# A change to a kernel

A Trainium2 kernel in raw Bass. Each change is traced through the code before it is run; then its result is given, and at the end why.

## The inputs

From the reference program:

~~~python
D_MODEL = 1024
BATCH = 1
SEQ = 256
DEPTH = 2
HEAD_DIM = 64
MIX_WIDTH = D_MODEL
FOX_HEADS = MIX_WIDTH // (4 * HEAD_DIM)
MOBA_HEADS = MIX_WIDTH // (4 * HEAD_DIM)
RWKV_HEADS = MIX_WIDTH // (2 * HEAD_DIM)
FOX_WIDTH = FOX_HEADS * HEAD_DIM
MOBA_WIDTH = MOBA_HEADS * HEAD_DIM
RWKV_WIDTH = RWKV_HEADS * HEAD_DIM
RWKV_DECAY_LORA = 64
RWKV_ICLR_LORA = 64
RWKV_GATE_LORA = 160
RWKV_GN_EPS = 64e-5
FOX_IN = 3 * FOX_WIDTH + FOX_HEADS
MOBA_IN = 3 * MOBA_WIDTH
RWKV_IN = 3 * RWKV_WIDTH + RWKV_DECAY_LORA + RWKV_ICLR_LORA + RWKV_GATE_LORA
IN_WIDTH = FOX_IN + MOBA_IN + RWKV_IN
FOX_QBLOCK = 128
MOBA_BLOCK = 256
MOBA_TOPK = 3
MOBA_QCHUNK = 32
ROPE_THETA = 500000.0
ROPE_DIM = HEAD_DIM // 4
FFN_DIM = 2816
MEM_LEN = 256
XATTN_HEADS = 4
XATTN_HEAD_DIM = 128
XATTN_WIDTH = XATTN_HEADS * XATTN_HEAD_DIM
NORM_EPS = 1e-6
CONV_WIDTH = 512
CONV_KSIZE = 3
ATTN_HEADS = 8
ATTN_WIDTH = ATTN_HEADS * HEAD_DIM
IDX_HEADS = 8
IDX_DIM = 64
INDEX_TOPK = 256
Q_BLOCK = 128
def setup_inputs(seed=0):
    out = dict(first_inputs(seed))
    for name, value in second_inputs(seed + 1).items():
        if name != "x":
            out[name + "_2"] = value
    return out
def setup_inputs(seed=0):
    import zlib
    import numpy as np
    out = dict(_drawn_inputs(seed))
    spreads = {}
    factors = {'ffn1_norm': 2.978,
     'fox_q_gain': 8.0,
     'fox_k_gain': 8.0,
     'moba_q_gain': 8.0,
     'moba_k_gain': 8.0,
     'rwkv_k_k': 4.614,
     'rwkv_ln_w': 4.202,
     'rwkv_ln_b': 3.519,
     'xattn_norm': 8.0,
     'xattn_mem_norm': 8.0,
     'xattn_q_gain': 8.0,
     'xattn_k_gain': 8.0,
     'ffn2_norm': 3.615,
     'q_norm_g_2': 29.268,
     'k_norm_g_2': 32.713,
     'norm_g_2': 2.811,
     'pool_scale_2': 8.0}
    for name, (base, spread) in spreads.items():
        noise = np.random.default_rng([zlib.crc32(name.encode()), seed]).standard_normal(out[name].shape)
        drawn = base * np.exp(spread * noise) if base else spread * noise
        out[name] = __import__('jax').numpy.asarray(drawn.astype(out[name].dtype))
    for name, factor in factors.items():
        out[name] = (out[name] * factor).astype(out[name].dtype)
    return out
~~~

## The kernel

This version passes the check below. Parts that the changes do not touch are left out, as marked.

~~~python
import numpy as np
import concourse.bass as bass
from concourse import mybir
F32 = mybir.dt.float32
F32R = mybir.dt.float32r
BF16 = mybir.dt.bfloat16
I32 = mybir.dt.int32
ACT = mybir.ActivationFunctionType
ALU = mybir.AluOpType
AX = mybir.AxisListType.X
P = 128
S = 256
NT = S // P
# ... lines 14 to 18 left out
ZR = 1824
HD = 64
# ... lines 21 to 28 left out
STREAM = UNITS + RING
assert UNITS1 % RING == 0 and UNITS2 % RING == 0
EPS = 1e-6
GN_EPS = 64e-5
NEG = -1e30
TAKEN = -3e38
ZQ, ZK, ZV, ZF, ZN = ZR, ZR + 512, ZR + 1024, ZR + 1536, ZR + 1540
PC = {n: 512 * i for i, n in enumerate(["q", "k", "v", "iq", "ik"])}
PC["iw"] = PC["ik"] + 64
# ... lines 38 to 44 stand in the diff
R_FB = ZR + 512 * 9
R_N = R_FB + 4
PW_NORM, PW_CONV, PW_N = 0, 8, 20
Q_GQ, Q_GK, Q_PS, Q_N = 0, 512, 1024, 1536
def constants():
    s = np.arange(P)[:, None]
    t = np.arange(P)[None, :]
    same = (s // 64) == (t // 64)
    c = {}
    c["ident"] = (s == t)
# ... lines 55 to 67 stand in the diff
    for g, w in enumerate((2, 4, 8, 16)):
        for q in range(S):
            lo = max(0, q - w + 1)
            band[g, lo:q + 1, q] = 1.0 / min(q + 1, w)
        band[g] -= np.eye(S)
    c["band"] = band.reshape(4, NT, P, S).transpose(2, 0, 1, 3).reshape(P, -1)
    inv = (500000.0 ** (-np.arange(0, 16, 2) / 16.0)).astype(np.float32)
    c["inv"] = np.repeat(inv[None, :], P, 0)
    inv2 = np.float32(1.0) / (10000.0 ** (np.arange(0, 64, 2) / 64.0)).astype(np.float32)
    ang = (np.arange(S, dtype=np.float32)[:, None] * inv2[None, :]).astype(np.float32).astype(np.float64)
# ... lines 78 to 88 left out
class Token:
    def __init__(self, sem, val):
        self.sem, self.val = sem, val
class Engine:
# ... lines 93 to 95 left out
    def wait(self, *toks):
        for t in toks:
            if t is None:
                continue
            if isinstance(t, (list, tuple)):
                self.wait(*t)
            elif not isinstance(t.val, int):
                self.e.wait_ge(t.sem, t.val)
            elif self.seen.get(id(t.sem), 0) < t.val:
                self.seen[id(t.sem)] = t.val
                self.e.wait_ge(t.sem, t.val)
    def done(self, ins):
        self.n += 1
        ins.then_inc(self.sem, 1)
        return Token(self.sem, self.n)
class Program:
# ... lines 112 to 117 left out
        self.last_v = None
# ... lines 119 to 136 left out
        self.SM = sb("small", [P, 512], F32)
# ... lines 138 to 140 left out
        self.PS = nc.alloc_psum_tensor("ps", [P, 8 * 512], F32)
# ... lines 142 to 146 left out
    def V(self, method, *args, after=(), **kw):
        self.dve.wait(self.last_v, *after)
        self.last_v = self.dve.done(method(*args, **kw))
        return self.last_v
    def A(self, out, in_, func, after=(), **kw):
        self.act.wait(*after)
        return self.act.done(self.act.e.activation(out, in_, func, **kw))
    def bank(self, b, n=512, nb=1):
        return self.PS[:, b * 512:b * 512 + (n if nb == 1 else nb * 512)]
    def mem(self, *shape):
        n = int(np.prod(shape))
        v = self.arena[:, self.top:self.top + n]
        self.top += n
        assert self.top <= self.arena_n, (self.top, self.arena_n)
        if len(shape) == 1:
            return v
        names = "abcd"[:len(shape)]
        return v.rearrange(f"p ({' '.join(names)}) -> p {' '.join(names)}", **dict(zip(names, shape)))
    def c(self, name):
        o, n = COFF[name]
        return self.C[:, o:o + n]
    def event(self, name, val):
        return Token(self.ev[name], val)
    def split_next(self):
# ... lines 171 to 173 left out
        use = self.scope_use + m // RING
        self.act.e.wait_ge(self.s_load[i], use * 16 + 16)
        self.act.e.wait_ge(self.s_mm, n + 1)
        self.act.e.activation(self.whi[i][:, :, :], self.raw[i][:, :, :], ACT.Copy).then_inc(self.s_hi, 1)
        self.dve.e.wait_ge(self.s_hi, n + 1)
        self.dve.e.tensor_tensor(self.wlo[i][:, :, :], self.raw[i][:, :, :], self.whi[i][:, :, :].bitcast(F32),
                                 ALU.subtract).then_inc(self.s_lo, 1)
    def products(self, jobs, ahi, alo, after=()):
# ... lines 182 to 205 left out
    def gemm_steps(self, banks, nk, kt0=0, width=512, toks=None, after=(), first=True):
# ... lines 207 to 213 left out
    def rstd(self, out, ss, n, eps, tok):
        self.dve.wait(tok)
        t = self.dve.done(self.dve.e.tensor_scalar(out, ss, 1.0 / n, eps, ALU.mult, ALU.add))
        return self.power(out, t)
# ... lines 218 to 221 left out
    def turn(self, cols, banks, gain=None, kt0=0, ready=None):
        toks, left = [None] * kt0, {}
        for k, src in enumerate(cols):
            b = banks[k % len(banks)]
            self.pe.wait(ready[k] if isinstance(ready, list) else ready, left.get(b))
# ... lines 227 to 243 left out
    def norm_turn(self, src, gain, banks, halves, slot=0, junk=None):
        toks = self.turn([[src[:, t, k * P:(k + 1) * P] for t in range(NT)] for k in range(8)], banks, gain,
                         ready=[halves[k // 4] for k in range(8)])
        rs, ss = (self.SM[:, o:o + NT] for o in (72 + 4 * slot, 74 + 4 * slot))
# ... lines 248 to 260 left out
    def project(self, nk, toks, after=()):
# ... lines 262 to 266 left out
    def ffn_in(self, j, toks=None):
        after = [] if toks else [self.event("h_ready", 2 * j)]
# ... lines 269 to 275 left out
        for t in range(NT):
# ... lines 277 to 280 left out
            self.dve.e.scalar_tensor_tensor(self.H[:, t, :], self.bank(4 + t)[:, 256:512], self.rs[0][t],
                                            self.SG[:, t, :], ALU.mult, ALU.mult).then_inc(self.ev["h_ready"], 1)
    def ffn_turn(self, j, first=False):
# ... lines 284 to 291 left out
        for kk in range(2):
            self.act.wait(self.event("h_turned", 2 * j + (kk + 1)))
            self.act.e.activation(self.HHI[:, kk, :], self.bank(6 + kk, S), ACT.Copy).then_inc(self.ev["ht_hi"], 1)
            self.dve.wait(self.event("ht_hi", 2 * j + (kk + 1)))
            self.dve.e.tensor_tensor(self.HLO[:, kk, :], self.bank(6 + kk, S), self.HHI[:, kk, :].bitcast(F32),
                                     ALU.subtract).then_inc(self.ev["ht_lo"], 1)
    def ffn_out(self, j):
        toks = []
# ... lines 300 to 316 left out
    def ffn(self, gain, jb, halves):
        toks = self.norm_turn(self.X, gain, [6, 7, 0, 1, 2, 3], halves)
        self.ffn_in(jb, toks)
        self.pe.wait(toks)
        for b in range(4):
            self.pe.e.matmul(self.bank(b), self.zero[:, 0:P], self.zero[:, :], start=True, stop=False,
                             skip_group_check=True)
# ... lines 324 to 331 left out
        toks = self.ffn_out(jb + NJ - 1)
        return [self.add_half(h, [h, 2 + h], 0.5, toks[h]) for h in range(2)]
    def column_group(self, dst, g, col, width, banks, before, toks=(), func=None):
        tok = yield from self.gemm_steps(
            banks, 8, width=width, after=[*toks, self.event("z_act", before + 2), self.event("z_dve", before + 2)])
        cols = slice(col, col + width) if isinstance(col, int) else bass.ds(col, width)
        self.act.wait(tok)
        self.act.e.activation(dst[:, 0, cols], self.bank(banks[0], width), func or ACT.Copy,
                              scale=self.rs[0][0]).then_inc(self.ev["z_act"], 1)
        if func is None:
            self.dve.wait(tok)
            self.dve.e.tensor_scalar(dst[:, 1, cols], self.bank(banks[1], width), self.rs[0][1], None,
                                     ALU.mult).then_inc(self.ev["z_dve"], 1)
        else:
            self.act.e.activation(dst[:, 1, cols], self.bank(banks[1], width), func,
# ... lines 347 to 355 left out
            for u in range(2):
                g = i * 2 + u
                self.drain(self.column_group(dst, g, g * 512, 512, [2 * u, 2 * u + 1], g - 1))
        self.loop(count, 8, body)
        return [self.event("z_act", 2 * count + 2), self.event("z_dve", 2 * count + 2)]
    def weave(self, *threads, pace=(1.0, 1.0)):
        clocks = [[0.0, n, t] for n, t in enumerate(threads)]
        while clocks:
            now = min(clocks, key=lambda c: (c[0], c[1]))
# ... lines 365 to 371 stand in the diff
        e.wait(ready)
        x3 = x.rearrange("p (h d) -> p h d", h=nh)
        t = e.done(e.e.tensor_tensor(tmp, x, x, ALU.mult))
        e.wait(t)
        t = e.done(e.e.tensor_reduce(sm, tmp.rearrange("p (h d) -> p h d", h=nh), AX, ALU.add))
        t = self.rstd(sm, sm, hd, EPS, t)
        yield 1.5 + nh * hd / 500
        e.wait(t)
        t = e.done(e.e.tensor_tensor(x3, x3, sm.unsqueeze(2).to_broadcast([P, nh, hd]), ALU.mult))
# ... lines 381 to 384 left out
    def rope(self, x, nh, half, cos, sin, tmp, ready):
        e = self.dve
        e.wait(ready)
        x1, x2 = x[:, :, 0:half], x[:, :, half:2 * half]
        cb, sb = (a.unsqueeze(1).to_broadcast([P, nh, half]) for a in (cos, sin))
        v = tmp[:, 0:3 * nh * half].rearrange("p (a h d) -> p a h d", a=3, h=nh)
# ... lines 391 to 395 left out
        e.e.tensor_tensor(x1, x1, v[:, 0], ALU.subtract)
        return e.done(e.e.tensor_tensor(x2, v[:, 2], v[:, 1], ALU.add))
    def turn_plain(self, dst, src, n, b, ready, gain=None, free=None, on=None):
        self.pe.wait(ready, free)
        for k in range(n):
            ins = self.pe.e.transpose(self.bank(b)[:, k * P:(k + 1) * P], src[:, k * P:(k + 1) * P], self.c("ident"))
        tp = self.pe.done(ins)
        e = on or self.act
        e.wait(tp)
        v = self.bank(b, n * P).rearrange("p (k c) -> p k c", k=n)
        if e is self.act:
            return e.done(e.e.activation(dst, v, ACT.Copy, scale=gain if gain is not None else 1.0))
        if gain is not None:
            return e.done(e.e.tensor_scalar(dst, v, gain, None, ALU.mult))
        return e.done(e.e.tensor_copy(dst, v))
    def softmax_pv(self, nh, hd, SB, nk, v_of, out, PT, tok, free, banks_t, bank_o, res):
        dve, act, pe = self.dve, self.act, self.pe
        mx, sm = self.SM[:, 32:32 + nh], self.SM[:, 48:48 + nh]
# ... lines 414 to 428 left out
        left, ready = {}, {}
        for g in range(0, len(todo), per):
            b = banks_t[(g // per) % len(banks_t)]
            part = todo[g:g + per]
            pe.wait(te[part[-1][0]], left.get(b), free)
# ... lines 434 to 446 left out
        for h in range(nh):
            for k in range(nkt):
                pe.wait(ready[h, k])
# ... lines 450 to 454 left out
        tp = pe.done(ins)
        dve.wait(tp, tr)
        o3 = self.bank(bank_o, nh * hd).rearrange("p (h d) -> p h d", h=nh)
        self.last_v = dve.done(dve.e.tensor_tensor(out.rearrange("p (h d) -> p h d", h=nh), o3,
                                                   sm.unsqueeze(2).to_broadcast([P, nh, hd]), ALU.mult))
        res[:] = [self.last_v, tp]
        yield 0.8
    def load(self, name, dst, src):
        assert name not in self.loaded
        self.loaded[name] = True
        self.nc.scalar.dma_start(dst, src).then_inc(self.dma[name], 16)
        return Token(self.dma[name], self.layer_no * 16 + (self.dma_base[name] + 16))
    def attention(self, par, rows, t_z, banks):
        Z = self.Z
# ... lines 469 to 471 left out
        QT, KT, SB, PT = self.mem(2, S), self.mem(2, S), self.mem(4, S), self.mem(8 * P)
        for t_ in range(NT):
# ... lines 474 to 477 left out
        tmp = SB.rearrange("p h k -> p (h k)")
# ... lines 479 to 487 left out
        self.V(v.scalar_tensor_tensor, LF, f, 0.0, ab, ALU.min, ALU.subtract, after=[t])
# ... lines 489 to 492 left out
        for t_ in range(NT):
# ... lines 494 to 508 left out
        free = None
        for fox in (True, False):
# ... lines 511 to 525 left out
            for qt in range(NT):
                nk = P * (qt + 1)
                qs = slice(qt * P, (qt + 1) * P)
                pe.wait(tq, t_lf, free, self.last_v)
                for h in range(4):
                    hp, po = h // 2, HD * (h % 2)
                    out = self.bank((even, odd)[h % 2])[:, hp * S:hp * S + nk]
                    ins = pe.e.matmul(out, QT[po:po + HD, hp, qs], KT[po:po + HD, hp, 0:nk], start=True, stop=not fox,
                                      skip_group_check=True)
                    if fox:
                        for st in range(qt + 1):
                            cum = self.c("cum")[:, st * S:(st + 1) * S]
                            pe.e.matmul(out, cum[:, qs], LF[:, st, h:h + 1].to_broadcast([P, nk]), start=False,
                                        stop=False, skip_group_check=True)
                            ins = pe.e.matmul(out, LN[:, st, h:h + 1].to_broadcast([P, P]), cum[:, 0:nk],
                                              start=False, stop=st == qt, skip_group_check=True)
# ... lines 542 to 544 left out
                for g in range(2):
                    ps = self.bank((even, odd)[g]).rearrange("p (s k) -> p s k", s=2)
                    dst = SB[:, g::2, :]
                    mask = self.c("causal").unsqueeze(1).to_broadcast([P, 2, P])
                    t_s = self.V(v.scalar_tensor_tensor, dst[:, :, nk - P:nk], ps[:, :, nk - P:nk], scale, mask,
                                 ALU.mult, ALU.add, after=[tp, free])
                    if qt:
                        t_s = self.V(v.tensor_scalar, dst[:, :, 0:P], ps[:, :, 0:P], scale, None, ALU.mult)
                yield 1
                res = []
                yield from self.softmax_pv(4, HD, SB[:, :, 0:nk], nk,
                                           lambda h, k: Z[:, k, ZV + off + h * HD:ZV + off + (h + 1) * HD],
                                           Z[:, qt, ZQ + off:ZQ + off + 256], PT, t_s, free, [bt, odd], even, res)
                self.t_att, free = res
    def rwkv(self, par, rows, lora, t_z, banks, base):
        Z, act, pe = self.Z, self.act, self.pe
# ... lines 561 to 585 stand in the diff
        t = self.V(v.memset, ZS[0:1, :], 0.0, after=[t_z])
# ... lines 587 to 607 stand in the diff
            pe.wait(ta, t0)
            for i, w in enumerate((128, 128, 32)):
                ins = pe.e.transpose(self.bank(B0)[0:w, i * P:(i + 1) * P], L[:, i * P:i * P + w], self.c("ident"))
            tp = pe.done(ins)
            self.A(LT[:, 0:2, :], self.bank(B0, 256).rearrange("p (k c) -> p k c", k=2), ACT.Copy, after=[tp])
            ta = self.A(LT[0:32, 2, :], self.bank(B0)[0:32, 256:384], ACT.Copy)
            yield 2.5
            pe.wait(ta, lora)
            W = self.LORA
            pe.e.matmul(self.bank(B1), LT[0:64, 0, :], W[0:64, 0, :], start=True, stop=True)
            pe.e.matmul(self.bank(B2), LT[64:128, 0, :], W[64:128, 0, :], start=True, stop=True)
            pe.e.matmul(self.bank(B3), LT[:, 1, :], W[:, 1, :], start=True, stop=False)
            tp = pe.done(pe.e.matmul(self.bank(B3), LT[0:32, 2, :], W[0:32, 2, :], start=False, stop=True))
            yield 3.5
            self.V(v.tensor_tensor, T1, self.bank(B1), rows[:, R_W0:R_W0 + 512], ALU.add, after=[tp])
# ... lines 623 to 629 stand in the diff
            pe.wait(t_ld)
            tp = pe.done(pe.e.matmul(self.bank(B1), self.c("cum64"), T1, start=True, stop=True))
            for hp in range(4):
                ins = pe.e.matmul(self.bank(B2)[:, 2 * hp:2 * hp + 2], T1[:, hp * P:(hp + 1) * P], self.c("ones64"),
                                  start=True, stop=True, skip_group_check=True)
            tw = pe.done(ins)
            t_cx = self.V(v.tensor_tensor, T4, self.bank(B1), T1, ALU.subtract, after=[tp])
            self.A(T2, self.bank(B1), ACT.Exp, after=[tp, t_cx])
            self.A(T3, self.bank(B1), ACT.Exp, scale=-1.0)
# ... lines 639 to 645 stand in the diff
            t = self.power(sm, t)
# ... lines 647 to 656 stand in the diff
            self.V(v.tensor_tensor, T7, T7, T5, ALU.mult)
# ... lines 658 to 755 stand in the diff
                    pe.e.matmul(self.bank(B2)[:, cols], T3[co, cols], U[co, cols], start=True, stop=False,
# ... lines 757 to 788 stand in the diff
        K, VV = self.mem(NT, 512), self.mem(NT, 512)
        MEM = self.arena[:, self.top - 2048:self.top].rearrange("p (t d) -> p t d", t=NT)
        kt = self.KT.rearrange("p h k -> p (h k)")
        self.VV = VV
        act.wait(self.t_att)
        t_mem = self.load("d_mem", MEM, self.a["mem"].rearrange("(t p) d -> p t d", p=P))
        yield 4
        toks = self.norm_turn(MEM, pv[:, PV_MEM:PV_MEM + 8], banks, [t_mem, t_mem], slot=1, junk=kt)
        rs = self.rs[1]
        yield 6
        b = banks[:2]
        tok = yield from self.gemm_steps(b, 8, toks=toks, after=[toks])
        t_k = [self.A(K[:, t, :], self.bank(b[t]), ACT.Copy, after=[tok, self.t_rs[1]], scale=rs[t])
               for t in range(NT)][-1]
        tok = yield from self.gemm_steps(b, 8, after=[t_k])
        self.t_v = [self.A(VV[:, t, :], self.bank(b[t]), ACT.Copy, after=[tok], scale=rs[t]) for t in range(NT)][-1]
        self.t_kt = []
        tmp, sm = self.Z[:, 0, ZK:ZK + 512], self.SM[:, 116:120]
        for t_ in range(NT):
            self.last_v = t = yield from self.head_norm(K[:, t_, :], 4, P, tmp, sm, [t_k, self.last_v])
            yield 1
            self.t_kt.append(self.turn_plain(self.KT[:, :, t_ * P:(t_ + 1) * P], K[:, t_, :], 4, banks[2], t,
                                             gain=pv[:, PV_XK:PV_XK + 1], free=self.t_kt[-1:]))
    def cross_attention(self, halves):
# ... lines 813 to 817 left out
        QT, tmp = self.mem(4, S), self.mem(512)
        SB, PT, O = self.mem(4, S), self.mem(8 * P), self.mem(NT, 512)
        sm = self.SM[:, 0:4]
        toks = self.norm_turn(self.X, pv[:, PV_X:PV_X + 8], [4, 5, 6, 7], halves)
# ... lines 822 to 825 left out
        for t_ in range(NT):
            t = self.drain(self.head_norm(Q[:, t_, :], 4, P, tmp, sm, [t_q[t_], *toks, self.last_v]))
# ... lines 828 to 830 left out
        free = None
        for qt in range(NT):
            pe.wait(tq, self.t_kt, free)
            for h in range(4):
                ins = pe.e.matmul(self.bank(6 + h // 2)[:, (h % 2) * S:(h % 2 + 1) * S],
                                  QT[:, h, qt * P:(qt + 1) * P], self.KT[:, h, :], start=True, stop=True,
                                  skip_group_check=True)
# ... lines 838 to 843 left out
            free = res[1]
        toks = self.turn([[O[:, t, k * P:(k + 1) * P] for t in range(NT)] for k in range(4)], [4, 5, 6, 7],
                         ready=self.last_v)
        self.top = mark
        return self.project(4, toks, after=[self.last_v])
    def block1(self):
        a = self.a
        self.top = 0
        self.XN, self.H, self.SG = self.mem(NT, D), self.mem(NT, 256), self.mem(NT, 256)
        rows, self.LORA, pv, self.Z = self.mem(R_N), self.mem(3, 512), self.mem(48), self.mem(NT, ZN)
        self.PV = pv
        fixed = self.top
        def sources(first):
            return [[self.Z[:, t, first + k * P:first + (k + 1) * P] for t in range(NT)] for k in range(4)]
        def side(par, t_rows, toks, mark):
            widths = [512, 512, ZN - 6 * 512]
            for n, w in enumerate(widths):
                g = 4 + n
                t_z = yield from self.column_group(self.Z, g, 512 * g, w, [0, 1], g)
            yield from self.attention(t_rows, rows, t_z, [0, 1, 2])
            self.top = mark
            yield from self.memory_kv(par, [0, 1, 2])
            self.t_turned = self.turn(sources(ZQ), [2], ready=(self.t_att, self.t_kt))
            yield 3
            yield from self.gemm_steps([0, 1], 4, toks=self.t_turned, after=[self.t_v])
        def layer(l):
            par = self.load("d_par", pv[:, 0:PV_N], a["pv1"][bass.ds(l, 1)].rearrange("a p n -> p (a n)"))
            t_rows = self.load("d_rows", rows, a["rows1"][bass.ds(l, 1)].rearrange("a b n -> (a b) n").to_broadcast(
                [P, R_N]))
            lora = self.load("d_lora", self.LORA, a["lora"][bass.ds(l, 1)].rearrange("a k p n -> p (a k) n"))
            halves = self.ffn(pv[:, PV_FFN1:PV_FFN1 + 8], 0, [par, par])
            toks = self.norm_turn(self.X, pv[:, PV_MIX:PV_MIX + 8], [4, 5, 6, 7], halves)
# ... lines 876 to 882 stand in the diff
            for h in range(2):
                tok = self.gemm([2 * h, 2 * h + 1], 4, kt0=4, toks=toks, first=False)
                halves.append(self.add_half(h, [2 * h, 2 * h + 1], 1.0, tok))
            self.top = fixed
            halves = self.cross_attention(halves)
            self.ffn(pv[:, PV_FFN2:PV_FFN2 + 8], NJ, halves)
        self.layers(UNITS1, layer)
    def layers(self, per, layer):
        base = self.done_units
# ... lines 892 to 895 left out
        with self.nc.Fori(0, DEPTH, engines=self.compute) as l:
            for e in self.engines:
                e.n, e.seen = 0, {}
            self.last_v = None
# ... lines 900 to 911 left out
        self.last_v = None
    def block2(self):
# ... lines 914 to 917 left out
        self.XN = self.mem(NT, D)
        Pm, rows, PW, pv, band = self.mem(NT, PN), self.mem(Q_N), self.mem(4, P), self.mem(24), self.mem(4, NT, S)
# ... lines 920 to 928 left out
        def conv_and_pool(ready, par, t_rows, t_pw, b):
            left = None
            for g2 in range(2):
                pe.wait(ready["pu"], t_band, left)
# ... lines 933 to 941 left out
            for t in range(NT):
                pe.wait(left, t_pw)
# ... lines 944 to 970 left out
        def side(toks, par, t_rows, t_pw):
            silu = {"pg", "cg", "ag"}
            ready = {}
            extras = conv_and_pool(ready, par, t_rows, t_pw, 2)
            names = ["pu", "pg", "cb", "cc", "cx", "cg", "ag"] + ["mg"] * 6
            for n, name in enumerate(names):
                g = 5 + n
                func = ACT.Silu if name in silu else ACT.Sigmoid if name == "mg" else None
                ready[name] = yield from self.column_group(Pm, g, P2 + 512 * n, 512, [0, 1], g, func=func)
                if n:
                    yield next(extras, 0)
            t1 = self.A(self.AHI[:, 0:4, :], CV, ACT.Copy, after=[self.t_conv, *ready["mg"]])
            t1 = self.V(v.tensor_tensor, self.ALO[:, 0:4, :], CV, self.AHI[:, 0:4, :].bitcast(F32), ALU.subtract,
                        after=[t1])
            left = ready["mg"]
            for h in range(2):
                tok = yield from self.gemm_steps([0, 1], 4, toks=[t1] * 4, after=[left])
                left = self.merge(merged, col, 0, h, [0, 1], tok)
                yield 0
            toks = self.turn([[col(t, "pu")[:, k * P:(k + 1) * P] for t in range(NT)] for k in range(4)],
                             [2], kt0=4, ready=(self.t_pool, self.t_branch))
            yield 3
            for h in range(2):
                tok = yield from self.gemm_steps([0, 1], 4, kt0=4, toks=toks, after=[left])
                left = self.merge(merged, col, 2, h, [0, 1], tok)
            self.t_side = left
        def layer(l):
            par = self.load("d_par", pv[:, 0:PW_N], a["pv2"][bass.ds(l, 1)].rearrange("a p n -> p (a n)"))
            t_rows = self.load("d_rows", rows, a["rows2"][bass.ds(l, 1)].rearrange("a b n -> (a b) n").to_broadcast(
                [P, Q_N]))
            t_pw = self.load("d_lora", PW, a["poolw"][bass.ds(l, 1)].rearrange("a g p n -> p (a g) n"))
            toks = self.norm_turn(self.X, pv[:, PW_NORM:PW_NORM + 8], [4, 5, 6, 7], [par, par])
            self.column_loop(Pm, 2, toks)
# ... lines 1004 to 1010 stand in the diff
                             [4, 5, 6, 7], ready=t1)
            ready = []
            for h in range(2):
                banks = [2 * h, 2 * h + 1]
                tok = self.gemm(banks, 4, toks=toks, after=[t1])
                ready += [self.merge(merged, col, 1, h, banks, tok)] * 4
            toks = self.turn([[merged[t][:, k * P:(k + 1) * P] for t in range(NT)] for k in range(8)], [4, 5, 6, 7],
                             ready=ready)
            self.project(8, toks, after=[ready[-1]])
        self.layers(UNITS2, layer)
    def merge(self, merged, col, branch, h, banks, tok):
        v = self.dve.e
        for t in range(NT):
            g = col(t, "mg", 512, branch * D + h * 512)
            last = self.V(v.tensor_tensor, g, self.bank(banks[t]), g, ALU.mult, after=[tok])
            if branch:
                m = merged[t][:, h * 512:(h + 1) * 512]
                last = self.V(v.tensor_tensor, m, m, g, ALU.add)
# ... lines 1029 to 1032 left out
    def sparse_attention(self, Pm, col, rows, t_rows, t_p, banks):
# ... lines 1034 to 1036 left out
        xn = self.XN.rearrange("p a b -> p (a b)")
        QT, KT = (xn[:, i * 1024:(i + 1) * 1024].rearrange("p (h k) -> p h k", h=4) for i in range(2))
        IQT, IKT, SB, PT = self.mem(4, S), self.mem(S), self.mem(8, S), self.mem(16 * P)
        score, M2, SC = self.mem(S), self.mem(S), self.SM[:, 128:384]
        tmp = SB.rearrange("p a b -> p (a b)")
        IK2 = self.SM[:, 384:512]
        sm = self.SM[:, 0:16]
# ... lines 1044 to 1069 left out
        free = None
        last = t1
        def scores(A, B):
            pe.wait(tq, free, last)
            for h in range(8):
                bk, slot, po = s_banks[2 * (h // 4) + h % 2], (h // 2) % 2, HD * (h % 2)
# ... lines 1076 to 1078 left out
        for qt in range(NT):
# ... lines 1080 to 1083 left out
            act.wait(free, last)
            for n, bk in enumerate(s_banks):
                h0 = 4 * (n // 2) + n % 2
# ... lines 1087 to 1108 left out
            for n, bk in enumerate(s_banks):
                h0 = 4 * (n // 2) + n % 2
# ... lines 1111 to 1117 left out
            last, free = res
# ... lines 1119 to 1143 left out
        for _ in range(AHEAD):
# ... lines 1145 to 1161 left out
def units(w, cols=None):
# ... lines 1163 to 1168 left out
    both = np.stack([w_in[:, :FFN].reshape(D, NJ, 256), w_in[:, FFN:].reshape(D, NJ, 256)], 2)
    both = both.reshape(4, 2, P, NJ, 512).transpose(3, 0, 2, 1, 4).reshape(NJ, 4, P, 1024)
# ... lines 1171 to 1175 left out
def kernel(**inputs):
# ... lines 1177 to 1201 left out
    for l in range(DEPTH):
# ... lines 1203 to 1210 left out
        rows2.append(np.concatenate([np.tile(n["q_norm_g_2"][l], 8), np.tile(n["k_norm_g_2"][l], 8),
# ... lines 1212 to 1227 left out
~~~

## The check

Each version is built for the chip and then run in the instruction-level simulator with its race detector on. The run must end, and the outputs must be finite and agree with the reference within bounds. A version can fail by a data race, a semaphore race, a deadlock, NaN or inf, wrong values, a read of memory that it has not written, or a refusal by the build. The simulator fills memory that was never written with NaN and refuses most reads of bytes that still belong to an earlier tile. The race detector takes semaphore waits and drains, with what follows from them, as order. Queue order serves between TensorE's matmuls and transposes, except in the row-tile case below; on another engine it does not order a compute instruction's write after an earlier compute instruction's read, whatever the distance. It also counts as data races, when nothing orders them, two engines on one PSUM bank and 32-partition quadrant, reads included; two matmuls from different row tiles of one tiling mode into one bank and quadrant; and two Pool instructions in which different Q7 cores both read or both write the same 16 partitions, the cores being counted from each operand's start partition. A wait on an engine's compute instruction covers its earlier compute instructions. Most reads of SBUF or PSUM bytes last written under another tensor's name are refused, padding included.

## Change 1, to the kernel above

~~~diff
--- before.py
+++ after.py
@@ -38,7 +38,7 @@
 P2 = PC["iw"] + 8
 PC.update({n: P2 + 512 * i for i, n in enumerate(["pu", "pg", "cb", "cc", "cx", "cg", "ag", "mg"])})
 PN = PC["mg"] + 3 * D
-RWKV_WORDS = 4096 + 3 * 512 + 2048 + 2 * 512
+RWKV_WORDS = 2560 + 3 * 512 + 2048 + 2 * 512
 PV_FFN1, PV_MIX, PV_X, PV_MEM, PV_FFN2, PV_XQ, PV_XK, PV_N = 0, 8, 16, 24, 32, 40, 41, 42
 R_MU = 0
 R_W0, R_A0, R_KK, R_KA, R_RK, R_LW, R_LB, R_GQ, R_GK = (ZR + 512 * i for i in range(9))
@@ -55,13 +55,13 @@
     c["cum64"] = (s <= t) & same
     c["ones64"] = np.concatenate([(s // 64 == 0), (s // 64 == 1)], 1)
     c["cum"] = np.concatenate([(s + P * k) <= np.arange(S)[None, :] for k in range(NT)], 1)
-    up_strict, up_incl = (s < t) & same, (s <= t) & same
-    c["mask4"] = np.concatenate([up_strict, up_incl, up_strict, up_incl], 1)
+    i, j = s % 64, np.arange(64)[None, :]
+    c["ident64"] = i == j
+    c["mask4"] = np.concatenate([i < j, i <= j, i < j, i <= j], 1)
     for lv in range(6):
         b = 1 << lv
-        low = ((s // (2 * b)) == (t // (2 * b))) & ((s // b) % 2 == 1) & ((t // b) % 2 == 0)
-        c[f"low{lv}"] = low
-    c["lowT0"] = c["low0"].T
+        c[f"low{lv}"] = ((i // (2 * b)) == (j // (2 * b))) & ((i // b) % 2 == 1) & ((j // b) % 2 == 0)
+    c["lowT0"] = ((i // 2) == (j // 2)) & (i % 2 == 0) & (j % 2 == 1)
     c["bd"] = (s // 64 == t // 64)
     c["causal"] = np.where(t <= s, 0.0, NEG)
     band = np.zeros((4, S, S))
@@ -365,7 +365,6 @@
             try:
                 now[0] += next(now[2]) * pace[now[1]]
             except StopIteration:
-                print("CLK", now[:2])
                 clocks.remove(now)
     def head_norm(self, x, nh, hd, tmp, sm, ready, gain=None):
         e = self.dve
@@ -561,25 +560,24 @@
         v = self.dve.e
         B0, B1, B2, B3, B4 = banks
         side_top, self.top = self.top, base
-        shared = self.mem(4096)
+        shared = self.mem(2560)
         ZS = shared[:, 0:ZR]
         T1, T2, T4, T5, T7 = (shared[:, i * 512:(i + 1) * 512] for i in range(5))
+        L, LT = T2[:, 0:288], T4[:, 0:384].rearrange("p (k c) -> p k c", k=3)
+        MK = shared[:, 0:2048].rearrange("p (h a c) -> p h a c", h=8, a=4)
         T3, T6, T8 = (self.mem(512) for _ in range(3))
         TA = self.mem(4, 4, P)
-        MK = shared.rearrange("p (h a c) -> p h a c", h=8, a=4)
         RHS, ST = self.mem(512), self.mem(4, P)
-        mk0 = shared[:, 2560:4096]
         assert self.top == base + RWKV_WORDS
         self.top = side_top
-        L, LT = mk0[:, 0:288], mk0[:, 512:512 + 384].rearrange("p (k c) -> p k c", k=3)
-        ZS2 = self.XN.rearrange("p a b -> p (a b)")[:, 0:ZR]
         xn = self.XN.rearrange("p a b -> p (a b)")
-        TI, TIT = (xn[:, i * 1024:(i + 1) * 1024].rearrange("p (h c) -> p h c", h=8) for i in range(2))
-        hh = [self.H.rearrange("p a b -> p (a b)"), self.SG.rearrange("p a b -> p (a b)")]
-        XG = [x.rearrange("p (h c) -> p h c", h=4) for x in hh]
+        ZS2 = xn[:, 0:ZR]
+        TI, TIT = (xn[:, i * 512:(i + 1) * 512].rearrange("p (h c) -> p h c", h=8) for i in range(2))
+        G, GN = [T6, xn[:, 1024:1536]], xn[:, 1536:2048]
+        XG = [x.rearrange("p a b -> p (a b)")[:, 0:256].rearrange("p (h c) -> p h c", h=4) for x in (self.H, self.SG)]
         U, WCM = rows[:, 0:512], rows[:, 512:1536].rearrange("p (c h d) -> p c h d", c=2, h=4)
-        sm = self.SM[:, 0:8]
-        sm2, sm3, WC, MU = self.SM[:, 8:16], self.SM[:, 16:24], self.SM[:, 24:32], self.SM[:, 64:72]
+        sm, sm3, WC, MU = self.SM[:, 0:8], self.SM[:, 16:24], self.SM[:, 24:32], self.SM[:, 64:72]
+        bonus = [self.SM[:, 8:16], self.SM[:, 56:64]]
         act.wait(t_z)
         shifted = [self.load("d_shift1", ZS2[1:P, :], Z[0:P - 1, 1, 0:ZR]),
                    self.load("d_shift1_row", ZS2[0:1, :], Z[P - 1:P, 0, 0:ZR])]
@@ -587,21 +585,28 @@
         act.wait(t)
         shifted.append(self.load("d_shift0", ZS[1:P, :], Z[0:P - 1, 0, 0:ZR]))
         mu = rows[:, R_MU:R_MU + ZR]
-        for t_, z in ((1, ZS2), (0, ZS)):
-            zt = Z[:, t_, 0:ZR]
-            self.V(v.tensor_tensor, z, z, zt, ALU.subtract, after=[*shifted, par])
-            self.V(v.tensor_tensor, z, z, mu, ALU.mult)
-            self.V(v.tensor_tensor, zt, zt, z, ALU.add)
-            yield 6
+        pool = self.pool
+        pool.wait(*shifted, par, t_z)
+        t_shift = None
+        for out, a, b, op in ((ZS2, ZS2, Z[:, 1, 0:ZR], ALU.subtract), (ZS2, ZS2, mu, ALU.mult),
+                              (Z[:, 1, 0:ZR], Z[:, 1, 0:ZR], ZS2, ALU.add)):
+            pool.wait(t_shift)
+            t_shift = pool.done(pool.e.tensor_tensor(out, a, b, op))
+        zt = Z[:, 0, 0:ZR]
+        self.V(v.tensor_tensor, ZS, ZS, zt, ALU.subtract, after=[*shifted, par])
+        self.V(v.tensor_tensor, ZS, ZS, mu, ALU.mult)
+        self.V(v.tensor_tensor, zt, zt, ZS, ALU.add)
+        yield 6
         self.V(v.memset, ST, 0.0)
+        later, t_y = iter(()), None
         decay = -float(np.exp(-0.5))
         h3 = lambda x: x.rearrange("p (h d) -> p h d", h=8)
         bc = lambda s: s.unsqueeze(2).to_broadcast([P, 8, HD])
         for t_ in range(NT):
             r, k, val = (Z[:, t_, i * 512:(i + 1) * 512] for i in range(3))
             zl = Z[:, t_, 3 * 512:ZR]
-            t0 = self.last_v
-            self.A(L[:, 0:64], zl[:, 0:64], ACT.Tanh, after=[t0])
+            t0 = [self.last_v, t_shift if t_ else None]
+            self.A(L[:, 0:64], zl[:, 0:64], ACT.Tanh, after=t0)
             self.A(L[:, 64:128], zl[:, 64:128], ACT.Copy)
             ta = self.A(L[:, 128:288], zl[:, 128:288], ACT.Sigmoid)
             yield 1.5
@@ -623,7 +628,7 @@
             t = self.V(v.tensor_tensor, T5, self.bank(B2), rows[:, R_A0:R_A0 + 512], ALU.add)
             self.A(T1, T1, ACT.Sigmoid, after=[t])
             t_a = self.A(T5, T5, ACT.Sigmoid)
-            t_g = self.A(T6, self.bank(B3), ACT.Copy)
+            t_g = self.A(G[t_], self.bank(B3), ACT.Copy)
             yield 2.5
             t_ld = self.V(v.tensor_scalar, T1, T1, decay, None, ALU.mult, after=[t_a])
             yield 1
@@ -639,7 +644,7 @@
             self.A(T4, T4, ACT.Exp)
             t_e = self.A(WC, self.bank(B2, 8), ACT.Exp, after=[tw])
             yield 2
-            self.V(v.tensor_tensor, T7, k, rows[:, R_KK:R_KK + 512], ALU.mult)
+            self.V(v.tensor_tensor, T7, k, rows[:, R_KK:R_KK + 512], ALU.mult, after=t0)
             self.V(v.tensor_tensor, T8, T7, T7, ALU.mult)
             self.V(v.tensor_reduce, sm, h3(T8), AX, ALU.add)
             t = self.V(v.tensor_scalar, sm, sm, 1e-24, None, ALU.max)
@@ -647,10 +652,7 @@
             self.V(v.tensor_tensor, h3(T7), h3(T7), bc(sm), ALU.mult, after=[t])
             self.V(v.scalar_tensor_tensor, T8, T5, -1.0, rows[:, R_KA:R_KA + 512], ALU.add, ALU.mult)
             self.V(v.scalar_tensor_tensor, k, T8, 1.0, k, ALU.add, ALU.mult)
-            self.V(v.tensor_tensor, T8, r, k, ALU.mult)
-            self.V(v.tensor_tensor, T8, T8, rows[:, R_RK:R_RK + 512], ALU.mult)
-            self.V(v.tensor_reduce, sm2, h3(T8), AX, ALU.add)
-            yield 8
+            yield 6
             self.V(v.tensor_tensor, T2, r, T2, ALU.mult, after=[t_e])
             t_at = self.V(v.scalar_tensor_tensor, T4, T7, -1.0, T4, ALU.mult, ALU.mult)
             self.V(v.tensor_tensor, T8, k, T3, ALU.mult)
@@ -658,98 +660,107 @@
             t_bt = self.V(v.tensor_tensor, T3, T7, T3, ALU.mult)
             for c in range(2):
                 wc = WC.rearrange("p (h c) -> p c h", c=2)[:, c, :].unsqueeze(2).to_broadcast([P, 4, P])
-                self.V(v.tensor_tensor, WCM[:, c], wc, self.c("bd").unsqueeze(1).to_broadcast([P, 4, P]), ALU.mult)
+                pool.wait(t_e)
+                t_wcm = pool.done(pool.e.tensor_tensor(WCM[:, c], wc, self.c("bd").unsqueeze(1).to_broadcast(
+                    [P, 4, P]), ALU.mult))
             yield 4.5
-            tt = [self.turn_plain(TA[:, i], src, 4, b, t_bt, free=[t_g, t_e, t_cx])
+            tt = [self.turn_plain(TA[:, i], src, 4, b, t_bt, free=[t_g, t_e, t_cx, t_y])
                   for i, (src, b) in enumerate(((T4, B0), (T2, B4), (T3, B3), (T8, B1)))]
+            self.V(v.tensor_tensor, GN, r, k, ALU.mult, after=[t_shift])
+            self.V(v.tensor_tensor, GN, GN, rows[:, R_RK:R_RK + 512], ALU.mult)
+            t_bonus = self.V(v.tensor_reduce, bonus[t_], h3(GN), AX, ALU.add)
             yield 2.5
+            chunks = [slice(0, HD), slice(HD, P)]
             t_mk = []
-            for h in range(8):
-                hp, po = h // 2, HD * (h % 2)
-                b = banks[h % 5]
-                pe.wait(tt, t_mk[h - 5] if h >= 5 else None)
-                out = self.bank(b)
-                pe.e.matmul(out[:, 0:256], TA[po:po + HD, 2, hp, :], TA[po:po + HD, 0:2, hp, :], start=True, stop=True,
-                            skip_group_check=True)
-                ins = pe.e.matmul(out[:, 256:512], TA[po:po + HD, 3, hp, :], TA[po:po + HD, 0:2, hp, :], start=True,
-                                  stop=True, skip_group_check=True)
+            for n, h0 in enumerate((0, 1, 4, 5)):
+                po = HD * (h0 % 2)
+                pe.wait(tt)
+                for i in range(2):
+                    hp = h0 // 2 + i
+                    for co in chunks:
+                        for a in range(2):
+                            out = self.bank(banks[n])[co, i * 256 + a * P:i * 256 + (a + 1) * P]
+                            ins = pe.e.matmul(out, TA[po:po + HD, 2 + a, hp, co], TA[po:po + HD, 0:2, hp, co],
+                                              start=True, stop=True, skip_group_check=True)
                 tp = pe.done(ins)
-                t_mk.append(self.V(v.tensor_tensor, MK[:, h].rearrange("p a c -> p (a c)"), out, self.c("mask4"),
-                                   ALU.mult, after=[tp]))
-                yield 0.9
-            b4 = lambda n: self.c(n).unsqueeze(1).to_broadcast([P, 4, P])
-            p4 = lambda b: self.bank(b).rearrange("p (h c) -> p h c", h=4)
+                mask = self.c("mask4").unsqueeze(1).to_broadcast([P, 2, 256])
+                t_mk.append(self.V(v.tensor_tensor, MK[:, h0:h0 + 3:2].rearrange("p h a c -> p h (a c)"),
+                                   self.bank(banks[n]).rearrange("p (h x) -> p h x", h=2), mask, ALU.mult,
+                                   after=[tp]))
+                yield 1.8
+            b4 = lambda n: self.c(n).unsqueeze(1).to_broadcast([P, 4, HD])
+            p4 = lambda b: self.bank(b, 4 * HD).rearrange("p (h c) -> p h c", h=4)
             for g in range(2):
-                nb = (B3, B4)[g]
+                nb = (B4, B0)[g]
                 pe.wait(t_mk)
                 for i in range(4):
-                    h = 2 * i + g
-                    ins = pe.e.matmul(p4(nb)[:, i, :], TA[HD * g:HD * (g + 1), 0, i, :],
-                                      TA[HD * g:HD * (g + 1), 2, i, :], start=True, stop=True, skip_group_check=True)
+                    for co in chunks:
+                        ins = pe.e.matmul(p4(nb)[co, i, :], TA[HD * g:HD * (g + 1), 0, i, co],
+                                          TA[HD * g:HD * (g + 1), 2, i, co], start=True, stop=True,
+                                          skip_group_check=True)
                 tp = pe.done(ins)
+                self.V(v.tensor_tensor, TIT[:, g::2, :], MK[:, g::2, 0, :], b4("lowT0"), ALU.mult)
+                self.V(v.tensor_tensor, TIT[:, g::2, :], TIT[:, g::2, :], b4("ident64"), ALU.add)
                 self.V(v.tensor_tensor, TI[:, g::2, :], p4(nb), b4("low0"), ALU.mult, after=[tp])
-                self.V(v.tensor_tensor, TI[:, g::2, :], TI[:, g::2, :], b4("ident"), ALU.add)
-                self.V(v.tensor_tensor, TIT[:, g::2, :], MK[:, g::2, 0, :], b4("lowT0"), ALU.mult)
-                self.V(v.tensor_tensor, TIT[:, g::2, :], TIT[:, g::2, :], b4("ident"), ALU.add)
-                yield 2.5
+                self.V(v.tensor_tensor, TI[:, g::2, :], TI[:, g::2, :], b4("ident64"), ALU.add)
+                yield 1.5
             ready = [self.last_v, self.last_v]
-            xb, tb = (B0, B2), (B1, B3)
+            xb, tb = (B1, B3), (B2, B4)
             for lv in range(1, 6):
                 tx = []
                 for g in range(2):
                     pe.wait(ready[g])
                     for i in range(4):
-                        h = 2 * i + g
-                        ins = pe.e.matmul(p4(xb[g])[:, i, :], MK[:, h, 0, :], TI[:, h, :], start=True, stop=True,
-                                          skip_group_check=True)
+                        for co in chunks:
+                            ins = pe.e.matmul(p4(xb[g])[co, i, :], MK[co, 2 * i + g, 0, :], TI[co, 2 * i + g, :],
+                                              start=True, stop=True, skip_group_check=True)
                     tp = pe.done(ins)
                     tx.append(self.V(v.tensor_tensor, XG[g], p4(xb[g]), b4(f"low{lv}"), ALU.mult, after=[tp]))
+                    next(later, None)
                     yield 0.9
                 ready = []
                 for g in range(2):
                     pe.wait(tx[g])
                     for i in range(4):
                         h = 2 * i + g
-                        ins = pe.e.matmul(p4(xb[g])[:, i, :], XG[g][:, i, :], TIT[:, h, :], start=True, stop=True,
-                                          skip_group_check=True)
-                        if lv < 5:
-                            ins = pe.e.matmul(p4(tb[g])[:, i, :], TIT[:, h, :], XG[g][:, i, :], start=True,
+                        for co in chunks:
+                            ins = pe.e.matmul(p4(xb[g])[co, i, :], XG[g][co, i, :], TIT[co, h, :], start=True,
                                               stop=True, skip_group_check=True)
+                            if lv < 5:
+                                ins = pe.e.matmul(p4(tb[g])[co, i, :], TIT[co, h, :], XG[g][co, i, :], start=True,
+                                                  stop=True, skip_group_check=True)
                     tp = pe.done(ins)
                     t = self.V(v.tensor_tensor, TIT[:, g::2, :], TIT[:, g::2, :], p4(xb[g]), ALU.add, after=[tp])
                     if lv < 5:
                         t = self.V(v.tensor_tensor, TI[:, g::2, :], TI[:, g::2, :], p4(tb[g]), ALU.add)
                     ready.append(t)
-                    yield 1.8
+                    next(later, None)
+                    yield 1.6
             y = self.bank(B4)
-            self.V(v.memset, RHS[HD:P, :], 0.0)
-            t = self.V(v.memset, U[HD:P, :], 0.0)
-            for c in range(2):
-                co = slice(HD * c, HD * (c + 1))
-                pe.wait(self.last_v)
+            t_s = self.last_v
+            for c, co in enumerate(chunks):
+                pe.wait(t_s)
                 for hp in range(4):
                     cols = slice(hp * P, (hp + 1) * P)
                     pe.e.matmul(self.bank(B0)[co, cols], TA[:, 0, hp, co], ST[:, hp, :], start=hp == 0, stop=False,
                                 skip_group_check=True)
+                for h in range(8):
+                    hc = slice(h * HD, (h + 1) * HD)
+                    ins = pe.e.matmul(self.bank(B0)[co, hc], MK[co, h, 2, :], val[co, hc], start=False, stop=True,
+                                      skip_group_check=True)
+                t = self.A(RHS[co, :], self.bank(B0)[co, :], ACT.Copy, after=[pe.done(ins)])
+                for hp in range(4):
+                    cols = slice(hp * P, (hp + 1) * P)
                     pe.e.matmul(y[co, cols], TA[:, 1, hp, co], ST[:, hp, :], start=hp == 0, stop=False,
                                 skip_group_check=True)
-                for h in range(8):
-                    hc = slice(h * HD, (h + 1) * HD)
-                    ins = pe.e.matmul(self.bank(B0)[co, hc], MK[:, h, 2, co], val[:, hc], start=False, stop=True,
-                                      skip_group_check=True)
-                tp = pe.done(ins)
                 yield 2.5
-                t = self.A(RHS[co, :], self.bank(B0)[co, :], ACT.Copy, after=[tp, t])
-                yield 0.7
                 pe.wait(t)
                 for h in range(8):
                     hc = slice(h * HD, (h + 1) * HD)
-                    ins = pe.e.matmul(self.bank(B1)[co, hc], TIT[:, h, co], RHS[:, hc], start=True, stop=True,
+                    ins = pe.e.matmul(self.bank(B1)[co, hc], TIT[co, h, :], RHS[co, hc], start=True, stop=True,
                                       skip_group_check=True)
-                tp = pe.done(ins)
-                yield 1.2
-                t = self.A(U[co, :], self.bank(B1)[co, :], ACT.Copy, after=[tp])
-                yield 0.7
+                t = self.A(U[co, :], self.bank(B1)[co, :], ACT.Copy, after=[pe.done(ins)])
+                yield 1.6
                 pe.wait(t)
                 for hp in range(4):
                     cols = slice(hp * P, (hp + 1) * P)
@@ -757,32 +768,44 @@
                                 skip_group_check=True)
                     ins = pe.e.matmul(self.bank(B2)[:, cols], T8[co, cols], val[co, cols], start=False, stop=True,
                                       skip_group_check=True)
-                tp = pe.done(ins)
-                yield 1.8
-                self.V(v.tensor_tensor, ST, ST, p4(B2), ALU.add, after=[tp])
-                self.V(v.tensor_tensor, ST, ST, WCM[:, c], ALU.mult)
-                yield 1.4
-            for h in range(8):
-                hc = slice(h * HD, (h + 1) * HD)
-                pe.e.matmul(y[:, hc], MK[:, h, 1, :], U[:, hc], start=False, stop=False, skip_group_check=True)
-                ins = pe.e.matmul(y[:, hc], MK[:, h, 3, :], val[:, hc], start=False, stop=True, skip_group_check=True)
-            tp = pe.done(ins)
-            y3 = h3(y)
-            yield 2
-            self.V(v.tensor_reduce, MU, y3, AX, ALU.add, after=[tp])
-            self.V(v.tensor_scalar, MU, MU, 1.0 / HD, None, ALU.mult)
-            self.V(v.tensor_tensor, h3(r), y3, bc(MU), ALU.subtract)
-            self.V(v.tensor_tensor, T2, r, r, ALU.mult)
-            self.V(v.tensor_reduce, sm3, h3(T2), AX, ALU.add)
-            t = self.rstd(sm3, sm3, HD, GN_EPS, self.last_v)
-            self.V(v.tensor_tensor, h3(r), h3(r), bc(sm3), ALU.mult, after=[t])
-            self.V(v.tensor_tensor, r, r, rows[:, R_LW:R_LW + 512], ALU.mult)
-            self.V(v.tensor_tensor, r, r, rows[:, R_LB:R_LB + 512], ALU.add)
-            yield 6
-            self.V(v.tensor_tensor, h3(T2), h3(val), bc(sm2), ALU.mult)
-            self.V(v.tensor_tensor, r, r, T2, ALU.add)
-            self.t_rwkv = self.V(v.tensor_tensor, r, r, T6, ALU.mult, after=[t_g])
-            yield 2
+                self.V(v.tensor_tensor, ST, ST, self.bank(B2).rearrange("p (h c) -> p h c", h=4), ALU.add,
+                       after=[pe.done(ins)])
+                t_s = self.V(v.tensor_tensor, ST, ST, WCM[:, c], ALU.mult, after=[t_wcm])
+                for h in range(8):
+                    hc = slice(h * HD, (h + 1) * HD)
+                    pe.e.matmul(y[co, hc], MK[co, h, 1, :], U[co, hc], start=False, stop=False,
+                                skip_group_check=True)
+                    ins = pe.e.matmul(y[co, hc], MK[co, h, 3, :], val[co, hc], start=False, stop=True,
+                                      skip_group_check=True)
+                yield 3
+            t_y = self.A(r, y, ACT.Copy, after=[pe.done(ins), t_bonus, t_at])
+            later = self.group_norm(r, val, rows, GN, MU, sm3, bonus[t_], G[t_], [t_y, t_g])
+        for _ in later:
+            yield 1.5
+    def group_norm(self, r, val, rows, tmp, MU, ss, bonus, gate, ready):
+        v = self.dve.e
+        h3 = lambda x: x.rearrange("p (h d) -> p h d", h=8)
+        bc = lambda s: s.unsqueeze(2).to_broadcast([P, 8, HD])
+        self.V(v.tensor_reduce, MU, h3(r), AX, ALU.add, after=ready)
+        self.V(v.tensor_scalar, MU, MU, 1.0 / HD, None, ALU.mult)
+        yield
+        self.V(v.tensor_tensor, h3(r), h3(r), bc(MU), ALU.subtract)
+        yield
+        self.V(v.tensor_tensor, tmp, r, r, ALU.mult)
+        yield
+        self.V(v.tensor_reduce, ss, h3(tmp), AX, ALU.add)
+        t = self.rstd(ss, ss, HD, GN_EPS, self.last_v)
+        self.V(v.tensor_tensor, h3(tmp), h3(val), bc(bonus), ALU.mult)
+        yield
+        self.V(v.tensor_tensor, h3(r), h3(r), bc(ss), ALU.mult, after=[t])
+        yield
+        self.V(v.tensor_tensor, r, r, rows[:, R_LW:R_LW + 512], ALU.mult)
+        yield
+        self.V(v.tensor_tensor, r, r, rows[:, R_LB:R_LB + 512], ALU.add)
+        yield
+        self.V(v.tensor_tensor, r, r, tmp, ALU.add)
+        yield
+        self.t_rwkv = self.V(v.tensor_tensor, r, r, gate, ALU.mult)
     def memory_kv(self, par, banks):
         pv, act = self.PV, self.act
         self.KT = self.mem(4, S)
@@ -876,7 +899,8 @@
             t_z = self.column_loop(self.Z, 2, [*halves, *toks])
             self.top = fixed + RWKV_WORDS
             rec = self.rwkv(t_rows, rows, lora, [*t_z, *toks], [3, 4, 5, 6, 7], fixed)
-            self.weave(rec, side(par, t_rows, toks, fixed + RWKV_WORDS))
+            self.weave(rec, side(par, t_rows, toks, fixed + RWKV_WORDS),
+                       pace=(1.0, 1.55))
             self.gemm([2, 3], 4, toks=self.t_turned, after=[self.t_kt, self.t_turned])
             toks = self.turn(sources(0), [4, 5, 6, 7], kt0=4, ready=(self.t_rwkv,))
             halves = []
@@ -1004,7 +1028,7 @@
             t_q = self.drain(self.column_group(Pm, 4, PC["ik"], 72, [0, 1], 4))
             self.top = rest
             self.weave(self.sparse_attention(Pm, col, rows, t_rows, [*t_q, *toks], [3, 4, 5, 6, 7]),
-                       side(toks, par, t_rows, t_pw))
+                       side(toks, par, t_rows, t_pw), pace=(2.1, 1.0))
             for t in range(NT):
                 t1 = self.V(v.tensor_tensor, col(t, "q"), col(t, "q"), col(t, "ag"), ALU.mult, after=[self.t_side])
             toks = self.turn([[col(t, "q")[:, k * P:(k + 1) * P] for t in range(NT)] for k in range(4)],
~~~

### Trace

1. The diff in order.
- `RWKV_WORDS` drops by 1536 words.
- `mask4`, `low{lv}` and `lowT0` become 64 columns per block, and `ident64` is new.
- A `print` goes.
- `shared` shrinks to 2560. L and LT move into T2 and T4, MK becomes [8,4,64], and TI/TIT, G, GN and XG are recut. `bonus` takes SM 8:16 and 56:64.
- The t=1 token shift goes to Pool.
- `t0` becomes a list. The gate goes to `G[t_]`, T7 gains a wait, the bonus moves to GN, and WCM goes to Pool.
- Masks, inversion and recurrence run per 64-row chunk on B0–B4.
- The group norm becomes a generator run inside the next tile.
- `pace` arguments are added to two weaves.

2. Space. 2560 + 1536 + 2048 + 512 + 512 = 7168, and `RWKV_WORDS` = 2560+1536+2048+1024 = 7168, so the assert holds. KT now begins 1536 words lower. Does `cross_attention`, which starts at `fixed`, run into it? The printed allocations are 1024+512+1024+1024+1024 = 4608 words, below 7168, which leaves 2560 words for the omitted lines. MEM still covers exactly K and VV.

3. Constants. `i` is [128,1] and `j` is [1,64], so `mask4` is [128,256]. The masking reads two heads of 256 columns from a bank, matching `[P, 2, 256]`. For b=1, `low0` keeps i odd, j even in one pair, and `lowT0` is its transpose. The COFF lines are left out; nothing printed fixes the old widths.

4. Pool shift. It waits `*shifted, par, t_z`, so the DMAs that read Z and fill ZS2 have landed. Each of the three operations waits for the one before. DVE's own shift writes only Z[:,0] and ZS. Could a user of Z[:,1] or ZS2 run early? For t_=1, `t0` carries `t_shift`; ACT, PE and T7's `after=t0` wait on it. In t_=0, GN (`after=[t_shift]`) precedes the TIT writes over ZS2 on DVE, and every V waits its predecessor. G[1] is written by ACT only in t_=1, after `t0`. All Pool operands start at partition 0 and lie in SBUF, so each core keeps its own partitions. `self.pool` and its place in `self.compute` stand in omitted lines.

5. WCM on Pool. It overwrites mu, rows 512:1536. Pool's own mu read was waited for before its third shift. DVE's mu reads precede `t_ld`, then `tw`, then `t_e`, which Pool waits on. Reuse at t_=1: DVE's earlier reads of WCM precede the new `t_e` by the same path. ACT's rewrite of WC follows Pool's old read, because `t_s` waited `t_wcm`. ACT's U write at rows 0:512 follows `t_s`, after GN's wait on Pool.

6. L in T2 and LT in T4 against MK (0:2048). In t_=1, ACT writes L while the last y matmuls of t_=0 read MK? No: `t_y` made ACT wait the final matmul. T1 is written after `tp`, a later PE token. When MK is written, TA's transposes out of T4 and T2 are done, as the mask matmuls waited `tt` and V waits their `tp`. T7 at 2048:2560 lies outside MK.

7. Masks. n=0: heads 0,2, po=0, B0; n=1: heads 1,3, po=64, B1; n=2: heads 4,6, B2; n=3: heads 5,7, B3. One bank sees one row tile. Columns are i*256+a*128, 128 wide, ending at 512. `h0:h0+3:2` gives 5,7 for the last. The banks' earlier readers are in `tt`, or `free` for B2 (`t_e`).

8. Inversion seed. g=0 goes to B4 with rows 0–63 and g=1 to B0 with rows 64–127, after all of `t_mk`; one row tile per bank again. Levels: `xb[g][co]` uses row tile co and output quadrants co, so the two row tiles never share a bank and quadrant. The Trainium skill's PSUM page makes different row tiles of one tiling mode in one bank × quadrant a hazard, and of row tiles the check counts only that case. For lv=1, B4 holds the row-0 result of the seed; DVE read it before `ready`. In the second half `tx[g]` covers the read of xb[g], while tb's previous read is behind the previous `ready[g]`. At lv=5 tb is skipped, and nothing reads it.

9. Recurrence, c=0. B0[0:64] begins with `start=hp==0`, clearing only quadrants 0 and 1. hp 1..3 then overwrite under clear bits, and the MK products with K=64 accumulate on set bits. For c=1 the quadrants are 2 and 3, so y of c=0 in B4 keeps its bits, as the skill's PSUM page states zero regions. Do the mixed K=128 and K=64 writes break the row-tile rule? They are different tiling modes, and inside the 64-row mode each quadrant sees only tile co. B2 takes M=128 from row tile 0, then from row tile 64; `pe.wait(t_s)` follows DVE's read in between.

10. Removed memsets of RHS and U. Readers now take `RHS[co]`, `U[co]`, `TIT[co]` and `MK[co]`, all written for that chunk first. The y update with U and MK comes after the U wait; ST is overwritten by DVE only after PE's later token, past y's ST reads. At t_=1, the write of B4 by `turn_plain` waits `t_y`, and B2's lora write waits `t0`, which is behind ST's read.

11. Group norm. `t_y` writes r after `t_bonus` and `t_at`, so r's DVE readers are done. The generator has eight yields; 20 `next(later)` calls at t_=1 finish it during the third level. Does it clash with t_=1's own GN? The bonus reduction for t_=1 ends before the levels, and both sit on the DVE chain. bonus[0], G[0]=T6 and MU are untouched meanwhile. rstd's token `t` is waited before ss is used. The last generator is drained after the loop and sets `t_rwkv`. Whether SM 56:64 is used by attention is partly in omitted lines; the printed ranges (32:36, 48:52, 64:80, 116:120) avoid it.

12. Pace. Weave changes issue order only. The rec generator takes no weights in printed lines, and a wait names tokens already made.

13. Weighing. No printed line leaves an access unordered or a value altered: per-chunk products equal the old block-diagonal ones. The riskiest new access is Pool's write of Z[:,1] and ZS2 beside DVE and PE; `t_shift` in `t0` and at GN closes it. The remaining doubt is Pool's standing in the loop and SM 56:64. The forecast is a pass.

Verdict before the run: it passes the check (chance of passing: 80 in 100).

### Result

The version failed with a data race.

~~~text
PsumBankConflict: PSUM bank conflict (core 0): DVE READ(ps) and the earlier PE WRITE(ps) both use PSUM bank 1, partitions 0-31, and nothing orders them: the earlier instruction is PE instruction #1624 and engine DVE is only synchronized with PE instructions through #1621.
Prior Instruction I-2408 :  PE Matmult out=[dt.float32@ps_set+768:[[4096, 128], [1, 128]]] in=[dt.float32@const_tables_set+258:[[1930, 128], [1, 128]], dt.float32@arena_set+28071:[[30792, 128], [0, 128]]] start_tensor_calc=False stop_tensor_calc=True tile_size=(128, 128) tile_position=(0, 0)  update:S[done_pe]++1
Current Instruction I-2413 : DVE TensorScalarPtr wait:S[done_dve]>=118 out=[dt.float32@arena_set+26268:[[30792, 128], [512, 2], [1, 128]]] in=[dt.float32@ps_set+512:[[4096, 128], [256, 2], [1, 128]], 0.125, dt.float32@const_tables_set+1666:[[1930, 128], [0, 2], [1, 128]]] op0=AluOpType.mult reverse0=False op1=AluOpType.add reverse1=False apply_transpose=False is_tensor_scalar_addr=False is_scalar_tensor_tensor=True is_tensor_tensor_scan=False negate_second_output=False  update:S[done_dve]++1
~~~

## Trying a fix

The message: DVE's masked copy of PSUM bank 1 in `attention` is ordered only behind PE #1621, while #1624, head 3's last matmul with `LN`, writes that bank. The copy does name `tp`; the count behind that token is off by one. The change computes the last y matmul in the c loop, then runs `yield 3`, and calls `pe.done(ins)` only after the loop. During that yield `side` issues PE work and numbers its tokens without this increment, yet on PE the increment comes first. So each token taken there is reached one increment early. #1621 is likely the last y matmul, issued between heads 2 and 3: bank 0 is covered, bank 1 is not. A repair can number this increment before the other thread numbers one on PE: call `pe.done(ins)` before the yield. The other printed `done` calls follow their instruction with no yield between.

~~~diff
--- before.py
+++ after.py
@@ -778,6 +778,7 @@
                     ins = pe.e.matmul(y[co, hc], MK[co, h, 3, :], val[co, hc], start=False, stop=True,
                                       skip_group_check=True)
+                tp = pe.done(ins)
                 yield 3
-            t_y = self.A(r, y, ACT.Copy, after=[pe.done(ins), t_bonus, t_at])
+            t_y = self.A(r, y, ACT.Copy, after=[tp, t_bonus, t_at])
             later = self.group_norm(r, val, rows, GN, MU, sm3, bonus[t_], G[t_], [t_y, t_g])
         for _ in later:
~~~

The y token now takes its number where its matmul stands in PE's queue, so tokens that `side` takes during the yield match their increments again and the bank 1 read waits for #1624. The c=0 round gains one increment, counted in order and harmless; after the loop `tp` still names the c=1 matmul. No space changes. The risk is a second fault that this early race hid, in Pool's use or in left-out uses of `SM`. Chance of passing: 80 in 100.

The patched version passed the check.

The pass confirms that taking the token before `yield 3` closes the reported race, and no further fault shows. It does not by itself settle which matmul #1621 is, which the try inferred. The message's numbers fit it: with `qt` at 0 each head issues three matmuls, so #1621 stands right before head 3 if #1624 closes head 3. The patch cures the fault: counts again match the PE queue. It keeps the whole change and its overlap, and adds only an increment in the c=0 round, on which nothing waits; the patched version was not run on a chip.

## Why change 1 failed

The rule comes from `done`: it adds 1 to `self.n` and hangs the increment on the given `ins` when it is called, so numbers match the queue only if `done` calls come in queue order. Before the change, `tp = pe.done(ins)` stood ahead of `yield 2`. A chip would be exposed too: the wait really is too low, and the Trainium skill's PSUM page says colliding engines raise an error and corrupt reads.

The trace in hindsight. Step 12 went wrong at "Weave changes issue order only"; its "a wait names tokens already made" is true but not enough. It assumed that a token's number always follows its instruction's place on the queue.

Step 11 looked at `t_y` and its readers but did not ask where `pe.done(ins)` stands. `t_y` itself is safe, since the PE number it waits for is the higher one; the harm falls on the other thread's tokens, which no step examined.

The diff had the clue in its removed lines, where the token was taken before the yield. Step 13's "No printed line leaves an access unordered" is therefore false, and its riskiest access, the Pool shift, was not the one that failed. The patched version leaves that shift as it was and passes.

To carry over. When a generator-woven kernel numbers tokens at the call, check that no `yield` stands between emitting an instruction and calling `done` on it; if one does, examine the tokens the other thread takes on that engine in between. The same fault arises without a `yield` when a later instruction on that engine is numbered first.
